# A change to a kernel

A Trainium2 kernel in raw Bass. Each change is traced through the code before it is run; then its result is given, and at the end why.

## The inputs

From the reference program:

~~~python
D_MODEL = 1024
BATCH = 1
SEQ = 256
DEPTH = 2
N_MIXERS = 2
N_GLA_LAYERS = (DEPTH + 1) // 2
N_ATTN_LAYERS = DEPTH // 2
GRID_W = 64
GLA_HEADS = 4
GLA_KEY_DIM = D_MODEL // 2
GLA_VAL_DIM = D_MODEL
GLA_DK = GLA_KEY_DIM // GLA_HEADS
GLA_DV = GLA_VAL_DIM // GLA_HEADS
GLA_GATE_RANK = 16
GLA_GATE_NORMALIZER = 16.0
GLA_CHUNK = 64
GLA_IN_DIM = 2 * GLA_KEY_DIM + 2 * GLA_VAL_DIM + 2 * GLA_GATE_RANK
ATTN_HEAD_DIM = 128
ATTN_Q_HEADS = D_MODEL // ATTN_HEAD_DIM
ATTN_KV_HEADS = 2
ATTN_GROUP = ATTN_Q_HEADS // ATTN_KV_HEADS
ATTN_QKV_DIM = (ATTN_Q_HEADS + 2 * ATTN_KV_HEADS) * ATTN_HEAD_DIM
QUERY_BLOCK = 128
ROPE_THETA = 10000.0
ROPE_PAIRS_PER_AXIS = ATTN_HEAD_DIM // 4
D_FF = 2816
CONV_WIDTH = 3
NORM_EPS = 1e-6
N_A = (DEPTH + 1) // 2
N_B = DEPTH // 2
WIDTH = 3 * D_MODEL // 2
LRU_HEADS = 12
LRU_BLOCK = WIDTH // LRU_HEADS
CONV_A = 4
CONV_B = 3
LRU_C = 8.0
_drawn_inputs = setup_inputs
def setup_inputs(seed=0):
    out = dict(first_inputs(seed))
    for name, value in second_inputs(seed + 1).items():
        if name != "x":
            out[name + "_2"] = value
    return out
def setup_inputs(seed=0):
    import zlib
    import numpy as np
    out = dict(_drawn_inputs(seed))
    spreads = {}
    factors = {'norm_mix': 3.498,
     'norm_ffn': 4.679,
     'gla_norm': 7.648,
     'attn_q_norm': 8.0,
     'attn_k_norm': 8.0,
     'ffn_b_conv': 4.774,
     'norm_g_2': 3.184,
     'a_conv_b_2': 9.587,
     'a_gate_b_2': 33.029,
     'final_g_2': 8.026}
    for name, (base, spread) in spreads.items():
        noise = np.random.default_rng([zlib.crc32(name.encode()), seed]).standard_normal(out[name].shape)
        drawn = base * np.exp(spread * noise) if base else spread * noise
        out[name] = __import__('jax').numpy.asarray(drawn.astype(out[name].dtype))
    for name, factor in factors.items():
        out[name] = (out[name] * factor).astype(out[name].dtype)
    return out
~~~

## The kernel

This version passes the check below. Parts that the changes do not touch are left out, as marked.

~~~python
import math
from contextlib import ExitStack
import numpy as np
import concourse.bass as bass
from concourse import mybir
P = 128
D = 1024
S = 256
T = S // P
KC = D // P
EPS = 1e-6
GLA_HEADS, GLA_DK, GLA_DV, GLA_RANK, CHUNK = 4, 128, 256, 16, 64
GLA_KEYS = GLA_HEADS * GLA_DK
GATE_NORM = 16.0
Q_HEADS, KV_HEADS, HD = 8, 2, 128
GROUP = Q_HEADS // KV_HEADS
D_FF = 2816
WIDTH = 1536
LRU_HEADS = WIDTH // P
# ... lines 20 to 22 left out
RING = 6
FFN_ITERS = D_FF // 256
LRU_ITERS = LRU_HEADS // 2
# ... lines 26 to 29 left out
U_KV = U_FFN[0] + FFN_UNITS
U_AQ, U_AO = U_KV + 2, U_KV + 6
# ... lines 32 to 41 left out
C_GB = C_FFN[1] + 8 * D_FF // P
C_LCONV = C_GB + 2 * GLA_HEADS
# ... lines 44 to 46 left out
N_PAR = C_SCONV + 3 * SC_ITERS
R_FINAL, R_QN, R_KN = 0, D, D + HD
N_ROW = R_KN + HD
def generations():
    g, f, first, full = 0, 0, {}, {}
    stages = [("norm_mix0", 4, 4), ("rank", 1, 1), ("q", 2, 0), ("k", 2, 0), ("z", 4, 4),
# ... lines 53 to 59 stand in the diff
    for name, banks, signals in stages:
        first[name], full[name] = g, f + 1
# ... lines 62 to 75 stand in the diff
        for kind, e in (("x", j), ("g", j), ("d", j - 2)):
            if 0 <= e < LRU_ITERS:
                units[kind, e] = u
                u += 1
    assert u == U_SC
# ... lines 81 to 89 stand in the diff
XN = {"mix0": 0, "gla": 2, "ffn0": 4, "mix1": 6, "ffn1": 8, "lru": 10, "sc": 12}
HH = {"mix0": 0, "turn": 4, "ffn0": 8, "mix1": 12, "heads": 16, "ffn1": 24, "lru": 28, "sc": 32}
N_CONSTS = 3
STEP_FFN = [0, FFN_ITERS]
STEP_LRU = 2 * FFN_ITERS
STEP_SC = STEP_LRU + LRU_ITERS
RMS = {"mix0": 0, "gla": 2, "ffn0": 4, "mix1": 6, "k": 8, "q": 9, "ffn1": 11, "lru": 13, "sc": 15, "final": 17}
SUMS = {"mix0": 0, "gla": 2, "ffn0": 4, "mix1": 6, "ffn1": 8, "lru": 10, "sc": 12, "final": 14}
class Chain:
    def __init__(self, eng, sem):
        self.eng, self.sem, self.n, self.per, self.i = eng, sem, 0, 0, 0
    def mark(self, ins):
        ins.then_inc(self.sem, 1)
        self.n += 1
    def wait(self):
        self.eng.wait_ge(self.sem, self.n + self.per * self.i)
# ... lines 106 to 110 left out
def two_block_kernel(nc, x_in, stream, par_in, row_in, wr_in, gup_in, gatew_in, rope_in, out):
    f32, f32r, u32 = mybir.dt.float32, mybir.dt.float32r, mybir.dt.uint32
    ALU, ACT, AX = mybir.AluOpType, mybir.ActivationFunctionType, mybir.AxisListType
    ctx = ExitStack()
    with ctx:
        def sem(name):
            return ctx.enter_context(nc.semaphore(name))
        top = (nc.sbuf_base + 63) // 64 * 64
        def put(name, shape, dt=f32, at=None):
            nonlocal top
            offset = top if at is None else at
            if at is None:
                top += (4 * int(np.prod(shape[1:])) + 31) // 32 * 32
            return nc.alloc_sbuf_tensor_at(name, shape, dt, offset=offset)
# ... lines 125 to 129 left out
        h_hi = put("h_hi", [P, KC, S], f32r)
        h_lo = put("h_lo", [P, KC, S], f32r)
        par = put("par", [P, N_PAR])
        row = put("row", [P, N_ROW])
        wr = put("wr", [P, KC, 2 * GLA_RANK])
        gup = put("gup", [2 * GLA_RANK, 2, GLA_KEYS])
        rope = put("rope", [P, T, 2, HD])
        ident = put("ident", [P, P])
        causal = put("causal", [P, T, P])
# ... lines 139 to 145 stand in the diff
        xn_at = top
        xn = put("xn", [P, T, D])
        a_hi = put("a_hi", [P, 2, 2, S], f32r)
        a_lo = put("a_lo", [P, 2, 2, S], f32r)
        stage_at = top
        gatew_at = nc.sbuf_usable_end // 64 * 64 - 4 * LRU_HEADS * 2 * P
        gatew = put("gatew", [P, LRU_HEADS, 2 * P], at=gatew_at)
        def stage(at, end, *buffers):
            made = []
            for name, shape in buffers:
                made.append(put(name, shape, at=at))
                at += (4 * int(np.prod(shape[1:])) + 31) // 32 * 32
            assert at <= end, (buffers[0][0], at - end)
            return made
        sbuf_end = nc.sbuf_usable_end
        v, qT, kT, la = stage(stage_at, sbuf_end, ("v", [P, T, D]), ("qT", [P, GLA_HEADS, S]),
                              ("kT", [P, GLA_HEADS, S]), ("la", [P, 2, GLA_HEADS, S]))
        wr_hi = put("wr_hi", [P, KC, 2 * GLA_RANK], f32r, at=stage_at)
        wr_lo = put("wr_lo", [P, KC, 2 * GLA_RANK], f32r, at=stage_at + 4 * KC * 2 * GLA_RANK)
        lt, = stage(xn_at, stage_at, ("lt", [P, 2, GLA_HEADS, S]))
        ep, en, ed, dd, qd, ki, kd, qt, kt = stage(
            xn_at, stage_at, *((n, [P, 2, S]) for n in ("ep", "en", "ed", "dd", "qd", "ki", "kd")),
# ... lines 168 to 177 stand in the diff
        pt = put("pt", [P, 2, T, S], at=xn_at)
        kn = put("kn", [P, T, KV_HEADS * HD], at=xn_at + 4 * D + 2 * D)
        pm = put("pm", [P, 2, T, S], at=xn_at + 4 * D)
        xc, gg, rg, ig, ug, iu = stage(stage_at, gatew_at, *((n, [P, 2, S]) for n in ("xc", "gg", "rg", "ig", "ug", "iu")))
        xb, sgate, su, aa = stage(xn_at, xn_at + 4 * T * D, *((n, [P, 2, S]) for n in ("xb", "sgate", "su", "aa")))
        yy, actl = ig, iu
        cgs, pp, ct, sgs, ys, acts = stage(stage_at, gatew_at, *((n, [P, S]) for n in ("cgs", "pp", "ct", "sgs", "ys", "acts")))
        ring = ctx.enter_context(nc.psum_tensor("ring", [P, 4, 512], f32))
        acc = ctx.enter_context(nc.psum_tensor("acc", [P, T, D], f32))
# ... lines 187 to 193 left out
        used = sem("used")
        filled = sem("filled")
        ring_free = sem("ring_free")
        acc_free = [sem(f"acc_free{t}") for t in range(T)]
        sumsq = sem("sumsq")
        head_sumsq = sem("head_sumsq")
        rms_ready = sem("rms_ready")
        xn_ready = sem("xn_ready")
        h_hi_ready = sem("h_hi_ready")
# ... lines 203 to 205 left out
        dd_ready, exps_ready, prod_ready = sem("dd_ready"), sem("exps_ready"), sem("prod_ready")
        v_ready, sg_ready = sem("v_ready"), sem("sg_ready")
        taps_ready = sem("taps_ready")
# ... lines 209 to 216 stand in the diff
        branch_free = sem("branch_free")
        conv_ready = sem("conv_ready")
        gate_free = sem("gate_free")
# ... lines 220 to 224 left out
        def _(sp):
# ... lines 226 to 230 left out
            sp.dma_start(par[:, :], par_in).then_inc(consts_loaded, 16)
            sp.dma_start(wr[:, :, :], wr_in.rearrange("p (c n) -> p c n", c=KC)).then_inc(consts_loaded, 16)
# ... lines 233 to 251 left out
                sp.dma_start(out[0, t * P:(t + 1) * P, :], xn[:, t, :]).then_inc(out_stored, 16)
            sp.wait_ge(out_stored, 16 * T)
        @block.gpsimd
# ... lines 255 to 261 stand in the diff
            own.wait()
            nc.gpsimd.affine_select(out=ident[:, :], in_=ident[:, :], compare_op=ALU.is_equal, fill=0.0,
                                    base=0, pattern=[[-1, P]], channel_multiplier=1).then_inc(made, 1)
# ... lines 265 to 270 left out
            def rms(first, n, width):
                own.mark(nc.gpsimd.tensor_scalar(mean[:, first:first + n], stat[:, first:first + n],
                                                 1.0 / width, EPS, ALU.mult, ALU.add))
                own.wait()
                nc.gpsimd.tensor_tensor(rstd[:, first:first + n], mean[:, first:first + n],
                                        power[:, first:first + n], ALU.pow).then_inc(rms_ready, 1)
# ... lines 277 to 288 left out
            pool.wait_ge(filled, FULL["norm_mix1"] + 3)
            pool.wait_ge(rows_loaded, 32)
            for n, r in ((0, R_QN), (1, R_KN)):
                def weight(a, m):
                    return row[:, a:a + m].unsqueeze(1).to_broadcast([P, T, m])
                half = HD // 2
                nc.gpsimd.tensor_tensor(tabs[:, n, 0, :, :], rope[:, :, 0, :], weight(r, HD), ALU.mult).then_inc(tables_ready, 1)
                nc.gpsimd.tensor_tensor(tabs[:, n, 1, :, 0:half], rope[:, :, 1, 0:half], weight(r + half, half),
                                        ALU.mult).then_inc(tables_ready, 1)
                nc.gpsimd.tensor_tensor(tabs[:, n, 1, :, half:HD], rope[:, :, 1, half:HD], weight(r, half),
                                        ALU.mult).then_inc(tables_ready, 1)
            pool.wait_ge(head_sumsq, 1)
            rms(16, T * KV_HEADS, HD)
# ... lines 302 to 314 stand in the diff
        def _(act):
            own = Chain(act, act_own)
            def split(u, i=0, half=False):
                n = UNIT // 2 if half else UNIT
                act.wait_ge(raw_loaded[u % RAW], 16 * (u // RAW + 1) + 16 * (RING // RAW) * i)
                if u >= RING:
                    act.wait_ge(used, u - RING + 1 + RING * i)
                nc.scalar.activation(w_hi[:, u % RING, 0:n], raw[:, u % RAW, 0:n], ACT.Copy).then_inc(hi_split, 1)
            def sums(t, name):
                if name != "mix0":
                    act.wait_ge(acc_free[t], FREED[name])
                nc.scalar.activation(xn[:, t, :], x[:, t, :], ACT.Square, accum_out=stat[:, t:t + 1]).then_inc(sumsq, 1)
            def turned(name):
                for b in range(4):
                    act.wait_ge(filled, FULL["norm_" + name] + b)
# ... lines 330 to 347 left out
            for d in range(2):
                for b in range(2):
                    g = GEN["z"] + 2 * d + b
                    act.wait_ge(filled, FULL["z"] + 2 * d + b)
                    for k in range(2):
                        h = 2 * b + k
                        c = C_GB + GLA_HEADS * d + h
                        last = nc.scalar.activation(lt[:, d, h, :], ring[:, g % 4, k * S:(k + 1) * S], ACT.Abs,
                                                    bias=par[:, c:c + 1])
# ... lines 357 to 396 left out
            def ffn(n):
                B, G, C, J = U_FFN[n], GEN[f"ffn{n}"], C_FFN[n], STEP_FFN[n]
# ... lines 399 to 431 left out
            act.wait_ge(ring_free, GEN["kv"] + 2)
            nc.scalar.activation(sq[:, 0:T * KV_HEADS * HD].rearrange("p (t n) -> p t n", t=T), kv[:, :, 0:KV_HEADS * HD],
                                 ACT.Square).then_inc(sq_ready, 1)
# ... lines 435 to 460 stand in the diff
            turned("ffn1")
            split(U_FFN[1] + 4)
            ffn(1)
# ... lines 464 to 466 left out
            for j in range(LRU_ITERS + 1):
                e, plan = j - 1, LRU_AHEAD[j]
                if j < LRU_ITERS:
                    act.wait_ge(used, LRU_UNIT["x", j] + 1)
                    if j:
                        act.wait_ge(conv_ready, j)
                    nc.scalar.activation(xb[:, :, :], ring[:, BRANCH_BANK, :].rearrange("p (k s) -> p k s", k=2),
                                         ACT.Copy).then_inc(branch_free, 1)
                if j:
                    for k in range(2):
                        act.wait_ge(filled, FULL["lru"] + 2 * e + k)
# ... lines 478 to 482 left out
                    own.wait()
                    if e == 0:
                        act.wait_ge(sp4_ready, 1)
# ... lines 486 to 496 stand in the diff
                    act.wait_ge(branch_free, j + 1)
                    for k in range(2):
                        c = C_LCONV + 5 * (2 * j + k)
# ... lines 500 to 505 stand in the diff
                    nc.scalar.activation(sgate[:, :, :], ring[:, GATE_BANK, :].rearrange("p (k s) -> p k s", k=2),
                                         ACT.Sigmoid).then_inc(gate_ready, 1)
                for u in plan[1:2]:
                    split(u)
                if j:
                    act.wait_ge(act_ready, STEP_LRU + e + 1)
                    act.wait_ge(used, LRU_UNIT["d", e - 2] + 1 if e >= 2 else U_LRU)
                    nc.scalar.activation(a_hi[:, e % 2, :, :], actl[:, :, :], ACT.Copy).then_inc(a_hi_ready, 1)
# ... lines 514 to 519 left out
            def sc_step(e, i=0, splits=3):
                act.wait_ge(used, up_unit(U_SC, e, 0) + 1 + 6 * i)
                nc.scalar.activation(cgs[:, :], ring[:, (GEN["sc"] + 2 * e) % 4, 0:S], ACT.Copy).then_inc(cg_ready, 1)
                act.wait_ge(used, up_unit(U_SC, e, 1) + 1 + 6 * i)
                nc.scalar.activation(sgs[:, :], ring[:, (GEN["sc"] + 2 * e + 1) % 4, S:2 * S], ACT.Silu).then_inc(gate_ready, 1)
# ... lines 525 to 547 left out
        def _(dve):
            own = Chain(dve, dve_own)
            def split(u, i=0, half=False):
                n = UNIT // 2 if half else UNIT
                dve.wait_ge(hi_split, u + 1 + RING * i)
                nc.vector.tensor_tensor(w_lo[:, u % RING, 0:n], raw[:, u % RAW, 0:n], w_hi[:, u % RING, 0:n].bitcast(f32),
                                        ALU.subtract).then_inc(lo_split, 1)
# ... lines 555 to 575 left out
            def two(bank):
                return ring[:, bank % 4, :].rearrange("p (k s) -> p k s", k=2)
# ... lines 578 to 632 left out
            for d in range(2):
# ... lines 634 to 638 left out
                for h in range(GLA_HEADS):
                    order = slice(None) if d == 0 else slice(S - 1, None, -1)
# ... lines 641 to 688 left out
            for t in range(T):
                dve.wait_ge(rms_ready, RMS["gla"] + t + 1)
                for h in range(GLA_HEADS):
                    at = slice(h * GLA_DV, (h + 1) * GLA_DV)
# ... lines 693 to 700 left out
            def ffn(n):
                B, G, C, J = U_FFN[n], GEN[f"ffn{n}"], C_FFN[n], STEP_FFN[n]
                def conv(e, i, k):
                    dve.wait_ge(taps_ready, 2 * J + 2 * e + k + 1 + 4 * i)
                    bank = (G + 2 * e + k) % 4
                    for tap, out_at, in_at in ((0, slice(1, S), slice(0, S - 1)), (2, slice(0, S - 1), slice(1, S))):
                        for half in range(2):
                            c = C + 8 * (2 * e + k) + 4 * half + tap + 32 * i
                            lo = half * S
# ... lines 710 to 717 left out
                def step(e, i=0):
# ... lines 719 to 726 left out
                    nc.vector.tensor_tensor(a_lo[:, e % 2, :, :], actf[:, :, :], a_hi[:, e % 2, :, :].bitcast(f32),
                                            ALU.subtract).then_inc(a_lo_ready, 1)
# ... lines 729 to 741 left out
            turned("mix1")
            split(U_KV + 5)
            dve.wait_ge(used, U_KV + 2)
# ... lines 745 to 759 stand in the diff
            dve.wait_ge(sq_ready, 1)
            nc.vector.tensor_reduce(out=stat[:, 16:16 + NK], in_=sq[:, 0:NK * HD].rearrange("p (g n) -> p g n", g=NK),
                                    axis=AX.X, op=ALU.add).then_inc(head_sumsq, 1)
            split(U_AO + 1)
            dve.wait_ge(rms_ready, RMS["k"] + 1)
            dve.wait_ge(tables_ready, 6)
            for t in range(T):
                scale = rstd[:, 16 + t * KV_HEADS:16 + (t + 1) * KV_HEADS].unsqueeze(2).to_broadcast([P, KV_HEADS, HD])
                own.mark(nc.vector.tensor_tensor(kn[:, t, :].rearrange("p (h n) -> p h n", h=KV_HEADS),
                                                 kv[:, t, 0:KV_HEADS * HD].rearrange("p (h n) -> p h n", h=KV_HEADS), scale, ALU.mult))
                own.wait()
                rotate(kr[:, t, :], kn[:, t, :], rtmp[:, t * 256:t * 256 + KV_HEADS * HD], KV_HEADS, 1, t).then_inc(roped, 1)
# ... lines 772 to 817 stand in the diff
            turned("ffn1")
            split(U_FFN[1] + 4)
            ffn(1)
# ... lines 821 to 823 left out
            for j in range(LRU_ITERS + 1):
                e, plan = j - 1, LRU_AHEAD[j]
                if j:
                    dve.wait_ge(ri_ready, 2 * e + 2)
                    own.wait()
                    dve.wait_ge(conv_ready, e + 1)
# ... lines 830 to 835 stand in the diff
                                                            op0=ALU.add, op1=ALU.mult))
                    own.wait()
                    dve.wait_ge(sqrt_ready, e + 1)
                    own.mark(nc.vector.tensor_tensor(iu[:, :, :], su[:, :, :], iu[:, :, :], ALU.mult))
                    own.wait()
                    for k in range(2):
                        own.mark(nc.vector.tensor_tensor_scan(out=yy[:, k, :], data0=aa[:, k, :], data1=iu[:, k, :], initial=0.0,
                                                              op0=ALU.mult, op1=ALU.add))
# ... lines 844 to 862 stand in the diff
                    dve.wait_ge(gate_ready, STEP_LRU + j + 1)
                    nc.vector.tensor_tensor(gg[:, :, :], two(GATE_BANK), sgate[:, :, :], ALU.mult).then_inc(gate_free, 1)
                for u in plan[1:2]:
                    split(u)
                if j:
                    dve.wait_ge(a_hi_ready, STEP_LRU + e + 1)
                    nc.vector.tensor_tensor(a_lo[:, e % 2, :, :], actl[:, :, :], a_hi[:, e % 2, :, :].bitcast(f32),
                                            ALU.subtract).then_inc(a_lo_ready, 1)
# ... lines 871 to 876 left out
            def sc_step(e, i=0, splits=3):
                g = GEN["sc"] + 2 * e
                dve.wait_ge(cg_ready, e + 1 + 2 * i)
                nc.vector.tensor_tensor(pp[:, :], ring[:, g % 4, S:2 * S], cgs[:, :], ALU.mult).then_inc(ring_free, 1)
# ... lines 881 to 919 left out
        def _(pe):
            PARTS = ((0, 0), (0, 1), (1, 0))
            h_parts, w_parts, a_parts = (h_hi, h_lo), (w_hi, w_lo), (a_hi, a_lo)
            def ready(u, i=0):
                pe.wait_ge(lo_split, u + 1 + RING * i)
            def bank(g, i=0):
                if g >= 4:
                    pe.wait_ge(ring_free, g - 3 + 4 * i)
            def turn(name, g0, f_hook=None):
                for t in range(T):
                    pe.wait_ge(xn_ready, XN[name] + t + 1)
                    for kc in range(KC):
# ... lines 932 to 934 left out
                        lo = (kc % 2) * S + t * P
# ... lines 936 to 938 left out
            def wide(u, b, i=0, h_count=None, g=None, free=None):
# ... lines 940 to 945 left out
                for f in range(2):
                    for kc in range(KC):
                        if h_count is not None and f == 0 and kc % 2 == 0:
                            pe.wait_ge(ring_free, h_count + kc // 2 + 1)
                        for n, (a, c) in enumerate(PARTS):
                            lo = kc * 256 + f * P
# ... lines 952 to 969 left out
            def of_h(a, kc, t):
                return h_parts[a][:, kc, t * P:(t + 1) * P]
            def project(u0):
                for n in range(4):
                    tall(u0 + n, of_h, (2 * n, 2 * n + 1), first=n == 0, end=n == 3)
# ... lines 975 to 1004 left out
            def scores(h):
# ... lines 1006 to 1009 left out
                for t in range(T):
                    lo = t * P
# ... lines 1012 to 1031 left out
            for t in range(T):
                pe.wait_ge(sg_ready, t + 1)
                for h in range(GLA_HEADS):
                    if t == 0:
                        pe.wait_ge(ring_free, GEN["att"] + 2 * h + 2)
                    at = slice(h * GLA_DV, (h + 1) * GLA_DV)
                    far = (1 - t) * P
                    nc.tensor.matmul(acc[:, t, at], qT[:, h, t * P:(t + 1) * P], v[:, t, at], start=True, stop=False,
                                     skip_group_check=True)
# ... lines 1041 to 1047 left out
            def ffn(n):
                B, G, J = U_FFN[n], GEN[f"ffn{n}"], STEP_FFN[n]
# ... lines 1050 to 1068 left out
            for n in range(2):
                ready(U_KV + n)
                for j in range(4):
                    kc = 4 * n + j
                    if kc % 2 == 0:
                        pe.wait_ge(ring_free, GEN["norm_mix1"] + kc // 2 + 1)
                    for t in range(T):
                        g = GEN["kv"] + t
                        if kc == 0:
                            bank(g)
                        for m, (a, c) in enumerate(PARTS):
# ... lines 1080 to 1132 stand in the diff
            turn("lru", GEN["norm_lru"])
            pe.wait_ge(gatew_loaded, 16)
            for j in range(LRU_ITERS + 2):
                if j < LRU_ITERS:
                    first = GEN["norm_lru"] if j == 0 else None
                    wide(LRU_UNIT["x", j], BRANCH_BANK, h_count=first, free=(branch_free, j) if j else (ring_free, GEN["lru"]))
                if 1 <= j <= LRU_ITERS:
                    e = j - 1
                    pe.wait_ge(conv_ready, e + 1)
                    if e:
                        pe.wait_ge(ri_ready, 2 * e)
                    for k in range(2):
# ... lines 1145 to 1148 left out
                        last.then_inc(filled, 1)
# ... lines 1150 to 1245 left out
    both = np.stack([np.concatenate([cos, cos], axis=1), np.concatenate([-sin, sin], axis=1)], axis=1)
# ... lines 1247 to 1275 left out
~~~

## The check

Each version is built for the chip and then run in the instruction-level simulator with its race detector on. The run must end, and the outputs must be finite and agree with the reference within bounds. A version can fail by a data race, a semaphore race, a deadlock, NaN or inf, wrong values, a read of memory that it has not written, or a refusal by the build. The simulator fills memory that was never written with NaN and refuses most reads of bytes that still belong to an earlier tile.

## Change 1, to the kernel above

~~~diff
--- before.py
+++ after.py
@@ -53,7 +53,6 @@
               ("att", 2 * GLA_HEADS, 2 * GLA_HEADS), ("o", 0, T), ("norm_turn", 4, 4),
               ("norm_ffn0", 4, 4), ("ffn0", 2 * FFN_ITERS, 0),
               ("norm_mix1", 4, 4), ("kv", 2, 0), ("kT", 1, 1), ("qT", 4, 4),
-              ("heads", 3 * Q_HEADS, 3 * Q_HEADS),
               ("norm_ffn1", 4, 4), ("ffn1", 2 * FFN_ITERS, 0),
               ("norm_lru", 4, 4), ("lru", 0, 2 * LRU_ITERS),
               ("norm_sc", 4, 4), ("sc", 2 * SC_ITERS, 0)]
@@ -62,14 +61,6 @@
         g, f = g + banks, f + signals
     return first, full
 GEN, FULL = generations()
-def head_gens():
-    order, n = {}, 0
-    for h in range(Q_HEADS + 2):
-        for kind, head in (("s", h), ("p", h - 1), ("o", h - 2)):
-            if 0 <= head < Q_HEADS:
-                order[kind, head] = n
-                n += 1
-    return order
 def lru_plan():
     units, u = {}, U_LRU
     for j in range(LRU_ITERS + 2):
@@ -81,9 +72,10 @@
     return units
 def up_unit(base, e, k):
     return base + k if e == 0 else base + 3 * e - 1 + k
-HEAD_AT = head_gens()
 LRU_UNIT = lru_plan()
 BRANCH_BANK, GATE_BANK, HEAD_BANK = 0, 1, 2
+SCORE_BANKS = [GEN["qT"] % 4, (GEN["qT"] + 1) % 4]
+TURNED_BANK, OUT_BANK = (GEN["qT"] + 2) % 4, (GEN["qT"] + 3) % 4
 LRU_AHEAD = [[97, 98, 99], [100, 101], [102, 103, 104], [105, 106, 107], [108, 109, 110], [111, 112, 113], []]
 LRU_AHEAD = [[U_LRU - 92 + u for u in step] for step in LRU_AHEAD]
 FREED = {"ffn0": 1, "mix1": 2, "ao": 3, "ffn1": 4, "lru": 5, "sc": 6, "final": 7}
@@ -139,7 +131,6 @@
         chunk_on = put("chunk_on", [P, S])
         zeros = put("zeros", [P, 512], f32r)
         power = put("power", [P, 20])
-        root = put("root", [P, 2])
         rt = put("rt", [2 * GLA_RANK, S])
         stat, mean, rstd = (put(n, [P, 20]) for n in ("stat", "mean", "rstd"))
         sp4, sp8, lam_e, lam_s, lam_q, lam_p = (put(n, [P, LRU_HEADS]) for n in ("sp4", "sp8", "lam_e", "lam_s", "lam_q", "lam_p"))
@@ -168,10 +159,10 @@
             ("qt", [P, 2, P]), ("kt", [P, 2, P]))
         sg = put("sg", [P, T, D], at=h_at + 4 * KC * S)
         cacc, sgl, actf = stage(stage_at, gatew_at, ("cacc", [P, 2, 2, S]), ("sgl", [P, 2, S]), ("actf", [P, 2, S]))
-        qn, qr, kv, kr, kT2 = stage(
-            stage_at, sbuf_end, ("qn", [P, T, D]), ("qr", [P, T, D]), ("kv", [P, T, 2 * KV_HEADS * HD]),
-            ("kr", [P, T, KV_HEADS * HD]), ("kT2", [P, KV_HEADS, S]))
-        qT2 = put("qT2", [P, Q_HEADS, S], at=stage_at)
+        qT2, qr, kv, kr, kT2, pos, neg = stage(
+            stage_at, sbuf_end, ("qT2", [P, Q_HEADS, S]), ("qr", [P, T, D]), ("kv", [P, T, 2 * KV_HEADS * HD]),
+            ("kr", [P, T, KV_HEADS * HD]), ("kT2", [P, KV_HEADS, S]),
+            ("pos", [P, T, Q_HEADS]), ("neg", [P, T, Q_HEADS]))
         rtmp, tabs, nb, sm, mx = stage(xn_at + 4 * D, stage_at, ("rtmp", [P, D]), ("tabs", [P, 2, 2, T, HD]),
                                    ("nb", [P, 2, T]), ("sm", [P, 2, T]), ("mx", [P, 2, T]))
         sq = put("sq", [P, D], at=xn_at)
@@ -209,8 +200,15 @@
         gate_ready = sem("gate_ready")
         act_ready = sem("act_ready")
         a_hi_ready, a_lo_ready = sem("a_hi_ready"), sem("a_lo_ready")
+        q_tile = sem("q_tile")
         sq_ready, roped = sem("sq_ready"), sem("roped")
+        scale_ready = sem("scale_ready")
         nb_ready, exp_ready = sem("nb_ready"), sem("exp_ready")
+        scores_ready = sem("scores_ready")
+        probs_ready = sem("probs_ready")
+        probs_turned = sem("probs_turned")
+        pt_ready = sem("pt_ready")
+        o_ready, o_free = sem("o_ready"), sem("o_free")
         lam_ready, sp4_ready = sem("lam_ready"), sem("sp4_ready")
         ri_ready, tanh_ready, decay_ready, sqrt_ready = (sem(n) for n in ("ri_ready", "tanh_ready", "decay_ready", "sqrt_ready"))
         cg_ready = sem("cg_ready")
@@ -255,7 +253,6 @@
         def _(pool):
             own = Chain(pool, pool_own)
             own.mark(nc.gpsimd.memset(power[:, :], -0.5))
-            own.mark(nc.gpsimd.memset(root[:, :], 0.5))
             nc.gpsimd.memset(zeros[:, :].bitcast(f32), 0.0).then_inc(made, 1)
             for b in (ident, causal, chunk_on):
                 own.mark(nc.gpsimd.memset(b[:, :] if b is not causal else b[:, :, :], 1.0))
@@ -302,13 +299,13 @@
             for t in range(T):
                 pool.wait_ge(head_sumsq, t + 2)
                 rms(Q_HEADS * t, Q_HEADS, HD)
+                pool.wait_ge(rms_ready, RMS["q"] + t + 1)
+                for buf, sign in ((pos, 1), (neg, -1)):
+                    nc.gpsimd.tensor_scalar(buf[:, t, :], rstd[:, Q_HEADS * t:Q_HEADS * (t + 1)], sign * HD ** -0.5, None,
+                                            ALU.mult).then_inc(scale_ready, 1)
             rms_of_x("ffn1")
             pool.dma_start(gatew[:, :, :], gatew_in.rearrange("p (h n) -> p h n", h=LRU_HEADS)).then_inc(gatew_loaded, 16)
             rms_of_x("lru")
-            for e in range(LRU_ITERS):
-                pool.wait_ge(tanh_ready, 2 * e + 2)
-                nc.gpsimd.tensor_tensor(su[:, :, :], ug[:, :, :], root[:, 0:2].unsqueeze(2).to_broadcast([P, 2, S]),
-                                        ALU.pow).then_inc(sqrt_ready, 1)
             rms_of_x("sc")
             rms_of_x("final")
         @block.scalar
@@ -435,26 +432,36 @@
             split(U_AO)
             split(U_AO + 1)
             for t in range(T):
-                act.wait_ge(used, U_AQ + 4)
+                if t == 0:
+                    act.wait_ge(q_tile, 1)
+                else:
+                    act.wait_ge(used, U_AQ + 4)
                 act.wait_ge(head_sumsq, t + 1)
                 nc.scalar.activation(sq[:, :], acc[:, t, :], ACT.Square).then_inc(sq_ready, 1)
-            split(U_AO + 2)
-            split(U_AO + 3)
-            for h in range(Q_HEADS + 2):
+                if t == 0:
+                    split(U_AO + 2)
+                    split(U_AO + 3)
+            act.wait_ge(scale_ready, 2 * T)
+            for h in range(Q_HEADS + 3):
                 if h < Q_HEADS:
-                    g = GEN["heads"] + HEAD_AT["s", h]
                     act.wait_ge(nb_ready, h + 1)
+                    if h >= 2:
+                        act.wait_ge(probs_turned, h - 1)
                     for t in range(T):
-                        nc.scalar.activation(pm[:, h % 2, t, :], ring[:, g % 4, t * S:(t + 1) * S], ACT.Exp,
-                                             bias=nb[:, h % 2, t:t + 1], scale=HD ** -0.5,
+                        nc.scalar.activation(pm[:, h % 2, t, :], ring[:, SCORE_BANKS[h % 2], t * S:(t + 1) * S], ACT.Exp,
+                                             bias=nb[:, h % 2, t:t + 1], scale=pos[:, t, h:h + 1],
                                              accum_out=sm[:, h % 2, t:t + 1]).then_inc(exp_ready, 1)
-                if h >= 2:
-                    act.wait_ge(filled, FULL["heads"] + HEAD_AT["o", h - 2])
-                    g = GEN["heads"] + HEAD_AT["o", h - 2]
-                    nc.scalar.activation(h_hi[:, h - 2, :], ring[:, g % 4, 0:S], ACT.Copy).then_inc(h_hi_ready, 1)
-                if h in (2, 5):
-                    split(U_AO + 4 + h // 5)
-            for u in range(U_AO + 6, U_AO + 8):
+                e = h - 2
+                if 0 <= e < Q_HEADS:
+                    act.wait_ge(probs_turned, e + 1)
+                    nc.scalar.activation(pt[:, e % 2, :, :], ring[:, TURNED_BANK, :].rearrange("p (k s) -> p k s", k=2),
+                                         ACT.Copy).then_inc(pt_ready, 1)
+                e = h - 3
+                if e >= 0:
+                    act.wait_ge(o_ready, e + 1)
+                    nc.scalar.activation(h_hi[:, e, :], ring[:, OUT_BANK, (e % 2) * S:(e % 2 + 1) * S],
+                                         ACT.Copy).then_inc(h_hi_ready, 1)
+            for u in range(U_AO + 4, U_AO + 8):
                 split(u)
             for t in range(T):
                 sums(t, "ffn1")
@@ -486,11 +493,6 @@
                     for k in range(2):
                         h = 2 * e + k
                         nc.scalar.activation(ug[:, k, :], rg[:, k, :], ACT.Tanh, scale=sp4[:, h:h + 1]).then_inc(tanh_ready, 1)
-                    for k in range(2):
-                        h = 2 * e + k
-                        nc.scalar.activation(aa[:, k, :], rg[:, k, :], ACT.Exp, scale=sp8[:, h:h + 1]).then_inc(decay_ready, 1)
-                for u in plan[:1]:
-                    split(u)
                 if j < LRU_ITERS:
                     if j:
                         act.wait_ge(branch_used, j)
@@ -500,6 +502,15 @@
                         last = nc.scalar.activation(xc[:, k, :], xb[:, k, :], ACT.Identity,
                                                     scale=par[:, c + 3:c + 4], bias=par[:, c + 4:c + 5])
                     last.then_inc(taps_ready, 1)
+                if j:
+                    for k in range(2):
+                        h = 2 * e + k
+                        nc.scalar.activation(aa[:, k, :], rg[:, k, :], ACT.Exp, scale=sp8[:, h:h + 1]).then_inc(decay_ready, 1)
+                    act.wait_ge(tanh_ready, 2 * e + 2)
+                    nc.scalar.activation(su[:, :, :], ug[:, :, :], ACT.Sqrt).then_inc(sqrt_ready, 1)
+                for u in plan[:1]:
+                    split(u)
+                if j < LRU_ITERS:
                     act.wait_ge(used, LRU_UNIT["g", j] + 1)
                     if j:
                         act.wait_ge(gate_free, j)
@@ -745,15 +756,20 @@
             for t in range(T):
                 nc.vector.tensor_copy(kv[:, t, :], ring[:, (GEN["kv"] + t) % 4, :]).then_inc(ring_free, 1)
             split(U_AO)
-            def rotate(o, a, tmp, heads, n, t):
+            def rotate(o, a, tmp, heads, n, t, freed=None):
                 half = HD // 2
                 view = a.rearrange("p (h a n) -> p h a n", h=heads, a=2)
                 own.mark(nc.vector.tensor_tensor(o.rearrange("p (h n) -> p h n", h=heads), a.rearrange("p (h n) -> p h n", h=heads),
                                                  tabs[:, n, 0, t, :].unsqueeze(1).to_broadcast([P, heads, HD]), ALU.mult))
                 for side in range(2):
-                    own.mark(nc.vector.tensor_tensor(
+                    last = nc.vector.tensor_tensor(
                         tmp.rearrange("p (h a n) -> p h a n", h=heads, a=2)[:, :, side, :], view[:, :, 1 - side, :],
-                        tabs[:, n, 1, t, side * half:(side + 1) * half].unsqueeze(1).to_broadcast([P, heads, half]), ALU.mult))
+                        tabs[:, n, 1, t, side * half:(side + 1) * half].unsqueeze(1).to_broadcast([P, heads, half]), ALU.mult)
+                    if side == 1 and freed is not None:
+                        last.then_inc(freed, 1)
+                        dve.wait_ge(freed, FREED["ao"])
+                    else:
+                        own.mark(last)
                 own.wait()
                 return nc.vector.tensor_tensor(o, o, tmp, ALU.add)
             NK = T * KV_HEADS
@@ -772,46 +788,39 @@
             dve.wait_ge(roped, T)
             for t in range(T):
                 dve.wait_ge(sq_ready, t + 2)
+                rotate(qr[:, t, :], acc[:, t, :], rtmp[:, :], Q_HEADS, 0, t, freed=acc_free[t]).then_inc(roped, 1)
                 nc.vector.tensor_reduce(out=stat[:, t * Q_HEADS:(t + 1) * Q_HEADS],
                                         in_=sq[:, :].rearrange("p (g n) -> p g n", g=Q_HEADS), axis=AX.X, op=ALU.add).then_inc(head_sumsq, 1)
-                dve.wait_ge(rms_ready, RMS["q"] + t + 1)
-                scale = rstd[:, t * Q_HEADS:(t + 1) * Q_HEADS].unsqueeze(2).to_broadcast([P, Q_HEADS, HD])
-                nc.vector.tensor_tensor(qn[:, t, :].rearrange("p (h n) -> p h n", h=Q_HEADS),
-                                        acc[:, t, :].rearrange("p (h n) -> p h n", h=Q_HEADS), scale, ALU.mult).then_inc(acc_free[t], 1)
-                dve.wait_ge(acc_free[t], FREED["ao"])
-                rotate(qr[:, t, :], qn[:, t, :], rtmp[:, :], Q_HEADS, 0, t).then_inc(roped, 1)
                 dve.wait_ge(roped, T + t + 1)
-            dve.wait_ge(filled, FULL["kT"])
-            nc.vector.tensor_copy(kT2[:, :, :], two(GEN["kT"])).then_inc(ring_free, 1)
+                if t == 0:
+                    split(U_AO + 2)
+                    dve.wait_ge(filled, FULL["kT"])
+                    nc.vector.tensor_copy(kT2[:, :, :], two(GEN["kT"])).then_inc(ring_free, 1)
             for b in range(4):
                 dve.wait_ge(filled, FULL["qT"] + b)
                 nc.vector.tensor_copy(qT2[:, 2 * b:2 * b + 2, :], two(GEN["qT"] + b)).then_inc(ring_free, 1)
-            split(U_AO + 2)
-            split(U_AO + 3)
-            for h in range(Q_HEADS + 2):
+            dve.wait_ge(scale_ready, 2 * T)
+            for h in range(Q_HEADS + 3):
                 if h < Q_HEADS:
-                    at = HEAD_AT["s", h]
-                    dve.wait_ge(filled, FULL["heads"] + at)
-                    own.mark(nc.vector.reduce_max(mx[:, h % 2, :], two(GEN["heads"] + at), AX.X))
+                    dve.wait_ge(scores_ready, h + 1)
+                    if h >= 2:
+                        dve.wait_ge(probs_ready, h - 1)
+                    own.mark(nc.vector.reduce_max(mx[:, h % 2, :], two(SCORE_BANKS[h % 2]), AX.X))
                     own.wait()
-                    nc.vector.tensor_scalar(nb[:, h % 2, :], mx[:, h % 2, :], -HD ** -0.5, None, ALU.mult).then_inc(nb_ready, 1)
-                    dve.wait_ge(exp_ready, 2 * h + 2)
-                    own.mark(nc.vector.reciprocal(mx[:, h % 2, :], sm[:, h % 2, :]))
+                    nc.vector.tensor_tensor(nb[:, h % 2, :], mx[:, h % 2, :], neg[:, :, h], ALU.mult).then_inc(nb_ready, 1)
+                e = h - 1
+                if 0 <= e < Q_HEADS:
+                    dve.wait_ge(exp_ready, 2 * e + 2)
+                    own.mark(nc.vector.reciprocal(mx[:, e % 2, :], sm[:, e % 2, :]))
                     own.wait()
-                    nc.vector.tensor_tensor(pm[:, h % 2, :, :], pm[:, h % 2, :, :], mx[:, h % 2, :].unsqueeze(2).to_broadcast([P, T, S]),
-                                            ALU.mult).then_inc(ring_free, 1)
-                if 1 <= h <= Q_HEADS:
-                    at = HEAD_AT["p", h - 1]
-                    dve.wait_ge(filled, FULL["heads"] + at)
-                    nc.vector.tensor_copy(pt[:, (h - 1) % 2, :, :], two(GEN["heads"] + at)).then_inc(ring_free, 1)
-                if h >= 2:
-                    at = HEAD_AT["o", h - 2]
-                    dve.wait_ge(h_hi_ready, HH["heads"] + h - 1)
-                    nc.vector.tensor_tensor(h_lo[:, h - 2, :], ring[:, (GEN["heads"] + at) % 4, 0:S], h_hi[:, h - 2, :].bitcast(f32),
-                                            ALU.subtract).then_inc(ring_free, 1)
-                if h in (2, 5):
-                    split(U_AO + 4 + h // 5)
-            for u in range(U_AO + 6, U_AO + 8):
+                    nc.vector.tensor_tensor(pm[:, e % 2, :, :], pm[:, e % 2, :, :], mx[:, e % 2, :].unsqueeze(2).to_broadcast([P, T, S]),
+                                            ALU.mult).then_inc(probs_ready, 1)
+                e = h - 3
+                if e >= 0:
+                    dve.wait_ge(h_hi_ready, HH["heads"] + e + 1)
+                    nc.vector.tensor_tensor(h_lo[:, e, :], ring[:, OUT_BANK, (e % 2) * S:(e % 2 + 1) * S], h_hi[:, e, :].bitcast(f32),
+                                            ALU.subtract).then_inc(o_free, 1)
+            for u in range(U_AO + 3, U_AO + 8):
                 split(u)
             residual(3, U_AO + 4)
             normed("ffn1")
@@ -830,6 +839,20 @@
                     if e:
                         dve.wait_ge(a_lo_ready, STEP_LRU + e)
                     nc.vector.tensor_tensor(iu[:, :, :], ig[:, :, :], xc[:, :, :], ALU.mult).then_inc(branch_used, 1)
+                if j < LRU_ITERS:
+                    dve.wait_ge(taps_ready, 2 * STEP_LRU + j + 1)
+                    for back in (1, 2, 3):
+                        for k in range(2):
+                            c = C_LCONV + 5 * (2 * j + k) + 3 - back
+                            last = nc.vector.scalar_tensor_tensor(
+                                out=xc[:, k, back:S], in0=xb[:, k, 0:S - back], scalar=par[:, c:c + 1],
+                                in1=xc[:, k, back:S], op0=ALU.mult, op1=ALU.add)
+                            if (back, k) != (3, 1):
+                                own.mark(last)
+                        if back < 3:
+                            own.wait()
+                    last.then_inc(conv_ready, 1)
+                if j:
                     dve.wait_ge(branch_used, e + 1)
                     dve.wait_ge(decay_ready, 2 * e + 2)
                     own.mark(nc.vector.scalar_tensor_tensor(out=iu[:, :, :], in0=aa[:, :, :], scalar=1.0, in1=iu[:, :, :],
@@ -844,19 +867,6 @@
                     own.wait()
                     dve.wait_ge(gate_free, e + 1)
                     nc.vector.tensor_tensor(actl[:, :, :], yy[:, :, :], gg[:, :, :], ALU.mult).then_inc(act_ready, 1)
-                if j < LRU_ITERS:
-                    dve.wait_ge(taps_ready, 2 * STEP_LRU + j + 1)
-                    for back in (1, 2, 3):
-                        for k in range(2):
-                            c = C_LCONV + 5 * (2 * j + k) + 3 - back
-                            last = nc.vector.scalar_tensor_tensor(
-                                out=xc[:, k, back:S], in0=xb[:, k, 0:S - back], scalar=par[:, c:c + 1],
-                                in1=xc[:, k, back:S], op0=ALU.mult, op1=ALU.add)
-                            if (back, k) != (3, 1):
-                                own.mark(last)
-                        if back < 3:
-                            own.wait()
-                    last.then_inc(conv_ready, 1)
                 for u in plan[:1]:
                     split(u)
                 if j < LRU_ITERS:
@@ -1080,53 +1090,76 @@
                             last = nc.tensor.matmul(ring[:, g % 4, :], of_h(a, kc, t), w_parts[c][:, (U_KV + n) % RING, j * 512:(j + 1) * 512],
                                                     start=kc == 0 and m == 0, stop=kc == KC - 1 and m == 2, skip_group_check=True)
                 last.then_inc(used, 1)
-            project(U_AQ)
-            def turn_heads(rows, heads, g0):
-                for h in range(heads):
-                    g = g0 + h // 2
-                    if h % 2 == 0:
+            for t in range(T):
+                for n in range(4):
+                    ready(U_AQ + n)
+                    for j in range(2):
+                        kc = 2 * n + j
+                        for half in range(2):
+                            for m, (a, c) in enumerate(PARTS):
+                                last = nc.tensor.matmul(acc[:, t, half * 512:(half + 1) * 512], of_h(a, kc, t),
+                                                        w_parts[c][:, (U_AQ + n) % RING, j * D + half * 512:j * D + (half + 1) * 512],
+                                                        start=kc == 0 and m == 0, stop=kc == KC - 1 and m == 2, skip_group_check=True)
+                    if t == 0 and n == 3:
+                        last.then_inc(q_tile, 1)
+                    if t == 1:
+                        last.then_inc(used, 1)
+                    if (t, n) == (1, 0):
+                        pe.wait_ge(roped, T)
+                        bank(GEN["kT"])
+                        for h in range(KV_HEADS):
+                            for tile in range(T):
+                                lo = h * S + tile * P
+                                last = nc.tensor.transpose(ring[:, GEN["kT"] % 4, lo:lo + P], kr[:, tile, h * HD:(h + 1) * HD], ident[:, :])
+                        last.then_inc(filled, 1)
+            for t in range(T):
+                pe.wait_ge(roped, T + t + 1)
+                for h in range(Q_HEADS):
+                    g = GEN["qT"] + h // 2
+                    if t == 0 and h % 2 == 0:
                         bank(g)
-                    for t in range(T):
-                        lo = (h % 2) * S + t * P
-                        last = nc.tensor.transpose(ring[:, g % 4, lo:lo + P], rows[:, t, h * HD:(h + 1) * HD], ident[:, :])
-                    if h % 2 == 1:
+                    lo = (h % 2) * S + t * P
+                    last = nc.tensor.transpose(ring[:, g % 4, lo:lo + P], qr[:, t, h * HD:(h + 1) * HD], ident[:, :])
+                    if t == T - 1 and h % 2 == 1:
                         last.then_inc(filled, 1)
-            pe.wait_ge(roped, T)
-            turn_heads(kr, KV_HEADS, GEN["kT"])
-            pe.wait_ge(roped, 2 * T)
-            turn_heads(qr, Q_HEADS, GEN["qT"])
-            for h in range(Q_HEADS + 2):
+            for h in range(Q_HEADS + 3):
                 if h < Q_HEADS:
-                    g = GEN["heads"] + HEAD_AT["s", h]
-                    bank(g)
+                    if h < 2:
+                        pe.wait_ge(ring_free, GEN["qT"] + h + 1)
+                    else:
+                        pe.wait_ge(exp_ready, 2 * h - 2)
                     if h % 2 == 0:
                         pe.wait_ge(ring_free, GEN["qT"] + h // 2 + 1)
                     for t in range(T):
-                        last = nc.tensor.matmul(ring[:, g % 4, t * S:(t + 1) * S], qT2[:, h, t * P:(t + 1) * P], kT2[:, h // GROUP, :],
-                                                start=True, stop=True, skip_group_check=True)
-                    last.then_inc(filled, 1)
-                if 1 <= h <= Q_HEADS:
-                    g = GEN["heads"] + HEAD_AT["p", h - 1]
-                    bank(g)
-                    pe.wait_ge(ring_free, GEN["heads"] + HEAD_AT["s", h - 1] + 1)
+                        last = nc.tensor.matmul(ring[:, SCORE_BANKS[h % 2], t * S:(t + 1) * S], qT2[:, h, t * P:(t + 1) * P],
+                                                kT2[:, h // GROUP, :], start=True, stop=True, skip_group_check=True)
+                    last.then_inc(scores_ready, 1)
+                e = h - 2
+                if 0 <= e < Q_HEADS:
+                    pe.wait_ge(probs_ready, e + 1)
+                    if e == 0:
+                        pe.wait_ge(ring_free, GEN["qT"] + 4)
+                    else:
+                        pe.wait_ge(pt_ready, e)
                     for t in range(T):
                         for kc in range(T):
                             lo = kc * S + t * P
-                            last = nc.tensor.transpose(ring[:, g % 4, lo:lo + P], pm[:, (h - 1) % 2, t, kc * P:(kc + 1) * P], ident[:, :])
-                    last.then_inc(filled, 1)
-                if h >= 2:
-                    g = GEN["heads"] + HEAD_AT["o", h - 2]
-                    bank(g)
-                    pe.wait_ge(ring_free, GEN["heads"] + HEAD_AT["p", h - 2] + 1)
-                    first_v = KV_HEADS * HD + (h - 2) // GROUP * HD
+                            last = nc.tensor.transpose(ring[:, TURNED_BANK, lo:lo + P], pm[:, e % 2, t, kc * P:(kc + 1) * P], ident[:, :])
+                    last.then_inc(probs_turned, 1)
+                e = h - 3
+                if e >= 0:
+                    pe.wait_ge(pt_ready, e + 1)
+                    if e >= 2:
+                        pe.wait_ge(o_free, e - 1)
+                    first_v = KV_HEADS * HD + e // GROUP * HD
                     for kc in range(T):
-                        last = nc.tensor.matmul(ring[:, g % 4, 0:S], kv[:, kc, first_v:first_v + HD], pt[:, h % 2, kc, :],
-                                                start=kc == 0, stop=kc == T - 1, skip_group_check=True)
-                    last.then_inc(filled, 1)
+                        last = nc.tensor.matmul(ring[:, OUT_BANK, (e % 2) * S:(e % 2 + 1) * S], kv[:, kc, first_v:first_v + HD],
+                                                pt[:, e % 2, kc, :], start=kc == 0, stop=kc == T - 1, skip_group_check=True)
+                    last.then_inc(o_ready, 1)
             for t in range(T):
                 pe.wait_ge(acc_free[t], FREED["ao"])
             for n in range(4):
-                pe.wait_ge(ring_free, GEN["heads"] + HEAD_AT["o", 2 * n + 1] + 1)
+                pe.wait_ge(o_free, 2 * n + 2)
                 tall(U_AO + n, of_h, (2 * n, 2 * n + 1), first=n == 0, end=n == 3, layer_ends=n == 3)
             turn("ffn1", GEN["norm_ffn1"])
             ffn(1)
~~~

### Trace

1. Hunks in order.
- Stages: "heads" (24 banks, 24 signals) and `HEAD_AT` go. `SCORE_BANKS`, `TURNED_BANK` and `OUT_BANK` are fixed from `GEN["qT"]`.
- SBUF: `root` and `qn` go. `qT2` joins the stage, and `pos`/`neg` are added.
- New semaphores: `q_tile`, `scale_ready`, `scores_ready`, `probs_ready`, `probs_turned`, `pt_ready`, `o_ready`, `o_free`.
- Pool makes `pos`/`neg` and no longer computes `su`.
- ScalarE: early `sq`, Exp scaled by `pos`, `pt` copy, new head loop. In LRU, taps come before decay, and a Sqrt writes `su`.
- VectorE: `rotate` reads `acc` directly, new head loop, LRU convolution earlier.
- TensorE: query projection tile by tile, kT inside it, three-stage head pipeline.

2. Counts. The removed stage is 24 generations, a multiple of 4, so later bank residues are unchanged. The old loop made 3 `ring_free` and 3 `filled` increments per head, 24 each; the new loop makes none. Later thresholds therefore match.

3. Space. The attention stage is 8192+8192+4096+2048+2048+64+64 = 24704 bytes, against 24576 for `v,qT,kT,la`. Dropping `root` returns 32, so the peak grows by 96. The printed fixed buffers include h 16384, row 5120, gup 4096, xn 8192 and a_hi/a_lo 8192. `raw`, `w_hi`, `w_lo` and `x` have left-out declarations, so an exact total cannot be formed. Growth is small.

4. Query projection. Tile 0 reads four units without incrementing `used`. Do all fit? U_KV to U_AQ+3 is six units, equal to RING. U_AO+2 needs `used >= U_AQ+1`, given at (t,n)=(1,0) before TensorE waits `roped >= 2`. The key rotation gives that without needing later query work. ScalarE's U_AO+3 needs U_AQ+2, given at (1,1). VectorE's `split(U_AO + 2)` follows ScalarE's. No cycle.

5. `acc`. Each tile is two banks. ScalarE reads tile 0 after `q_tile` while TensorE writes tile 1's banks. VectorE reads tile 0 after `sq_ready >= 2`. In `rotate`, side 1 raises `acc_free[t]` to 3, the same count that `qn` gave. `own.wait()` covers the other two products before the add, and TensorE waits `roped` before later reusing `acc`.

6. `sq` and statistics. ScalarE's tile 1 `sq` waits `head_sumsq >= 2`, the tile 0 reduction. Pool gets 3 at the last tile. `rms_ready` reaches 10 then 11, matching `RMS["q"] + t + 1`, before `pos` and `neg` are written. Both consumers wait `scale_ready >= 4`. Scores have query rows on partitions, so `pos[:, t, h:h + 1]` is the right per-partition scale. Rotation is linear and rstd positive, so the late scale and `mx * neg` are correct.

7. kT and qT. With kT at bank K, qT uses K+1, K+2, K+3, K. `bank(GEN["qT"]+3)` waits `ring_free >= GEN["kT"]+1`, made by VectorE's `kT2` copy at t=0. `filled` is raised only at t=1, with every half bank written.

8. Overlays. `pt` lies on `sq`; its first write follows `scale_ready`, hence the last `sq` reduction. `pm` lies on `rtmp`; its first write follows `nb_ready`, after both rotations. `qT2` no longer shares live bytes with another query buffer.

9. Head pipeline, progress. At h=0,1 TensorE fills both score banks. At h=2 it waits `exp_ready >= 2`, then `probs_ready >= 1`, which VectorE gives in trip 1. ScalarE's trip 2 waits `probs_turned >= 1`, given after scores(2). At h=6: exp_ready 10, probs_ready 5, pt_ready 4, o_free 2, all from earlier stages. At h=10 only out(7) remains. No deadlock.

10. SBUF reuse there. `pm` waits for turn(h-2). `mx` waits `probs_ready >= h-1`. `nb` follows VectorE's wait on head h-2's exps. `pt[e%2]` follows ScalarE's earlier `o_ready` wait for head e-2. These close.

11. Score and turned banks. scores(h) waits for head h-2's exps, which follow its maximum; turn(e) waits `pt_ready >= e`. Each bank is exclusive.

12. Output bank. Every head writes `ring[:, OUT_BANK, (e % 2) * S:(e % 2 + 1) * S]`: 1024 bytes of one 2048-byte bank, all four quadrants. The only reuse wait is `if e >= 2: pe.wait_ge(o_free, e - 1)`. Does something else order out(1) after the reads of head 0? At h=4 TensorE waits exp_ready 6, probs_ready 3 and pt_ready 2. ScalarE raises exp_ready 6 in trip 2, and pt_ready 2 in trip 3 before its `h_hi[:, 0, :]` copy. VectorE raises probs_ready 3 in trip 3 before its `h_lo[:, 0, :]` subtract. All three can be met with both reads of `OUT_BANK` outstanding.

13. Middle trip: out(4) waits o_free 3, meaning heads 0 to 2 are read. probs_ready 6 and pt_ready 5 again precede head 3's reads in program order. So the TensorE write of one half is unordered with ScalarE and VectorE reads of the other half, for every e >= 1. The bytes are disjoint, so values stay right. The Trainium skill's PSUM page says that two engines on one bank and quadrant collide even at disjoint columns, and that guarding must be by bank. Timing may separate them: four transposes precede out(e+1).

14. ScalarE against VectorE there: h_hi(e+1) follows an `nb_ready` that VectorE issues after subtract(e). Its marked maximum after that subtract leads to nb, so this pair has an order through VectorE's strict queue.

15. LRU. ScalarE's taps wait `branch_used >= j`, given by `ig * xc` without needing decay. `su` and `aa` are rewritten only after the previous trip's `act_ready`. `xc` is rewritten after the gates of e are filled. VectorE's in-place `iu` waits `branch_used >= e+1`. Sqrt waits both tanh halves and increments `sqrt_ready` once per e, matching its reader. The argument was already raised to 0.5, so the value is the same.

16. Weighing. No deadlock, missing write or arithmetic fault shows. The one fault is step 12: `OUT_BANK` is guarded by half, not by bank, beginning at head 1. The missing order is certain; its report depends on the detector treating a bank as the unit. The forecast is a PSUM bank conflict, with real room for a pass if only overlapping bytes or overlapping times are reported.

Verdict before the run: it fails with a data race (chance of passing: 45 in 100).

### Result

The version failed with a data race.

~~~text
PsumBankConflict: PSUM bank conflict (core 0): PE WRITE(ring) and the earlier Activation READ(ring) both use PSUM bank 1, partitions 0-31, and nothing orders them: the earlier instruction is Activation instruction #216 and engine PE is only synchronized with Activation instructions through #215.
Prior Instruction I-745 : ACT Activation wait:S[o_ready]>=1 out=[dt.float32r@h_hi_53_set:[[2048, 128], [1, 256]]] in=[dt.float32@ring_set+512:[[2048, 128], [1, 256]], 0, 1, 0] func=ActivationFunctionType.Copy  update:S[h_hi_ready]++1
Current Instruction I-4131 :  PE Matmult wait:S[pt_ready]>=2 out=[dt.float32@ring_set+768:[[2048, 128], [1, 256]]] in=[dt.float32@pt_112_set+512:[[1024, 128], [1, 256]], dt.float32@kv_101_set+256:[[1024, 128], [1, 128]]] start_tensor_calc=True stop_tensor_calc=False tile_size=(128, 128) tile_position=(0, 0) 
~~~

## Trying a fix

Steps 12 and 13 found it. I-745 is head 0's `h_hi` copy, Activation instruction #216; I-4131 is head 1's first output matmul, synchronized only through #215, in bank 1. Each output must wait for both reads of every earlier head: `o_free >= e`.

~~~diff
--- before.py
+++ after.py
@@ -1150,6 +1150,6 @@
                 if e >= 0:
                     pe.wait_ge(pt_ready, e + 1)
-                    if e >= 2:
-                        pe.wait_ge(o_free, e - 1)
+                    if e >= 1:
+                        pe.wait_ge(o_free, e)
                     first_v = KV_HEADS * HD + e // GROUP * HD
                     for kc in range(T):
~~~

VectorE raises `o_free` to e after head e-1's subtract, which waits for ScalarE's copy, so one wait orders both reads. For out(1) at trip 4, both readers finish trip 3 with only TensorE's trip 3 work, and later trips repeat this; no cycle arises. No count or space changes. The score and turned banks are already guarded whole. The remaining risk is a later fault in the reordered LRU part or an inaccurate result, which the stopped run hid. Chance of passing: 83 in 100.

The patched version failed with a data race.

~~~text
RaceCondition: Single-core race (core 0)
WRITE(gg_116) without proper synchronization with prior op READ(gg_116) which is DVE instruction #595, but this WRITE is only synchronized with DVE instructions through #594.
Prior Instruction I-2385 : DVE TensorTensor wait:S[gate_free]>=1 out=[dt.float32@iu_120_set:[[512, 128], [1, 512]]] in=[dt.float32@ig_118_set:[[512, 128], [1, 512]], dt.float32@gg_116_set:[[512, 128], [1, 512]]] op=AluOpType.mult  update:S[act_ready]++1
Current Instruction I-2389 : DVE TensorTensor wait:S[gate_ready]>=24 out=[dt.float32@gg_116_set:[[512, 128], [1, 512]]] in=[dt.float32@ring_set+512:[[2048, 128], [1, 512]], dt.float32@sgate_122_set:[[512, 128], [1, 512]]] op=AluOpType.mult  update:S[gate_free]++1
~~~

### A second try, on top of the first

The `OUT_BANK` fault is gone; the message shows a second fault that it hid. I-2385, VectorE #595, is trip 1's `actl` product for e=0, reading `gg`. I-2389, waiting `gate_ready` 24 = `STEP_LRU` 22 + 1 + 1, writes `gg` for j=1. Before the change the convolution stood between them, and its `own.wait()` calls, on products issued after `actl`, ordered the read too. The change moved that block ahead of `actl`, so nothing does: `gate_ready` comes from ScalarE, which waits `gate_free`, not `act_ready`, before that sigmoid. Queue order alone does not complete the read. The repair must wait for `act_ready >= STEP_LRU + j`, raised by `actl` of e=j-1, before writing `gg`; the convolution keeps its early place. `xc` is ordered through `branch_used` and `taps_ready`, `iu` through `a_lo_ready`.

~~~diff
--- before.py
+++ after.py
@@ -871,4 +871,6 @@
                     split(u)
                 if j < LRU_ITERS:
+                    if j:
+                        dve.wait_ge(act_ready, STEP_LRU + j)
                     dve.wait_ge(gate_ready, STEP_LRU + j + 1)
                     nc.vector.tensor_tensor(gg[:, :, :], two(GATE_BANK), sgate[:, :, :], ALU.mult).then_inc(gate_free, 1)
~~~

For j=1 the wait is for 23, which I-2385 raises; ScalarE uses the same threshold, `STEP_LRU + e + 1`. VectorE has already issued that product, whose inputs do not depend on the waiting write, so no deadlock can follow. No count or space changes. The other LRU buffers trace as ordered in the steady trips, and the last trip makes no new `gg`. What remains is a fault in later code or the final comparison of values. Chance of passing: 86 in 100.

The patched version passed the check.

The pass confirms both orders: each output follows every earlier head's reads, and each `gg` write follows the previous `actl` product. It says nothing of a chip, where the patched version was not run. The patch cures both faults. It gives up one overlap: an output can no longer be written while ScalarE or VectorE still reads the other half of `OUT_BANK`. The moved convolution and the fixed banks stay. The lines that write `rg` and the gate in `ig` are left out, so for these two the second try's sentence that the other LRU buffers trace as ordered rests on the passed run.

## Why change 1 failed

The skill's PSUM page decides the first case: two engines' accesses must be ordered per bank and quadrant, not by bytes. Before the change, `bank(g)` counted `ring_free` for a whole bank, raised by VectorE after both reads.

The second rule is the detector's: program order on one VectorE queue does not show that an earlier read has finished before a later write to the same buffer. There must be an explicit drain between the two, or a wait that counts, directly or through another engine that waited, the reader's own increment or that of a later compute instruction on its queue.

On a chip nothing prevents the bank overlap. If the accesses coincide, the page gives `PSUM_COLLISION` and mostly wrong data for the reader. Whether they coincide was not run.

The trace in hindsight. The forecast was right, and step 12 decided it. The result settles step 16's doubt: the detector takes the bank and quadrant as its unit, not the bytes.

Step 14 is false: "this pair has an order through VectorE's strict queue". `nb_ready` is waited on only in trips 0 to 7, so it covers `h_hi` up to head 4. Before `h_hi(5)`, `probs_turned` 7 and `o_ready` 6 need only `probs_ready` 7 and `o_free` 4, and subtract(4) comes later. In the patched version out(5) waits `o_free` 5, so `o_ready` 6 orders this pair as well.

Step 13's "four transposes precede out(e+1)" fails for out(7): trip 10 has none. Its "The bytes are disjoint, so values stay right" holds only while the accesses do not coincide: by the page a colliding reader mostly gets wrong data even at disjoint columns.

Step 16's "The one fault is step 12" is false, by the gap that step 14 missed and by the first try's run. Step 15 checked `xc`, `su`, `aa` and `iu` but not `gg`, which lost its order when the convolution moved.

To carry over. When a rewrite puts two pipelined results in the two halves of one PSUM bank, check that accesses by different engines to the same quadrants of that bank are ordered against each other, whichever half they touch and reads against reads included, and test any ordering chain in the draining trips too. When a block is moved, check which buffers its waits had ordered by the way.
